# A change to a kernel

A Trainium2 kernel in raw Bass. Each change is traced through the code before it is run; then its result is given, and at the end why.

## The inputs

From the reference program:

~~~python
D_MODEL = 1024
BATCH = 1
SEQ = 1024
DEPTH = 1
DEC_BATCH = 8
DEC_SEQ = 4
PAST_LEN = 4096
PAGE_SIZE = 128
HEAD_DIM = 64
ATT_HEADS = 8
ATT_KV_HEADS = 2
ATT_REP = ATT_HEADS // ATT_KV_HEADS
CMP_BLOCK = 32
CMP_STRIDE = 16
CMP_HIDDEN = 64
SEL_BLOCK = 64
SEL_TOPN = 16
WINDOW = 512
SEL_Q_BLOCK = 64
WIN_Q_BLOCK = 128
N_BUCKETS = 32
MAX_DISTANCE = 128
SSD_HEADS = 8
SSD_HEAD_DIM = 64
SSD_GROUPS = 2
SSD_REP = SSD_HEADS // SSD_GROUPS
SSD_STATE = 64
SSD_CONV = 4
SSD_CHUNK = 128
D_ATT = ATT_HEADS * HEAD_DIM
D_SSD = SSD_HEADS * SSD_HEAD_DIM
D_MIX = D_ATT + D_SSD
D_KV = ATT_KV_HEADS * HEAD_DIM
D_CONV = D_SSD + 2 * SSD_GROUPS * SSD_STATE
D_FF = ((8 * D_MODEL // 3 + 255) // 256) * 256
OFF_KV = D_ATT
OFF_GATE = OFF_KV + 6 * D_KV
OFF_Z = OFF_GATE + 3 * ATT_HEADS
OFF_XBC = OFF_Z + D_SSD
OFF_DT = OFF_XBC + D_CONV
D_IN = OFF_DT + SSD_HEADS
RMS_EPS = 1e-6
SEL_FORCE = 1e30
kernel_name = 'hymba_nsa_ssd_step'
~~~

The reference program's inputs, by name, type and shape:

~~~text
x_prompt: float32 [1, 1024, 1024]
x_sample: float32 [8, 4, 1024]
cache_k_cmp: float32 [1, 320, 128, 2, 64]
cache_v_cmp: float32 [1, 320, 128, 2, 64]
cache_k_sel: float32 [1, 320, 128, 2, 64]
cache_v_sel: float32 [1, 320, 128, 2, 64]
cache_k_win: float32 [1, 8, 512, 2, 64]
cache_v_win: float32 [1, 8, 512, 2, 64]
state_conv: float32 [1, 8, 3, 768]
state_ssm: float32 [1, 8, 8, 64, 64]
page_table: int32 [8, 32]
norm_mix: float32 [1, 1024]
w_in: float32 [1, 1024, 2592]
q_norm: float32 [1, 64]
k_norm: float32 [1, 64]
cmp_pe: float32 [1, 2, 32, 64]
cmp_w1: float32 [1, 2, 32, 64, 64]
cmp_w2: float32 [1, 2, 64, 64]
rel_bias: float32 [32, 8]
conv_w: float32 [1, 4, 768]
conv_b: float32 [1, 768]
dt_bias: float32 [1, 8]
a_log: float32 [1, 8]
d_skip: float32 [1, 8]
ssd_norm: float32 [1, 512]
w_out: float32 [1, 1024, 1024]
norm_ffn: float32 [1, 1024]
w_gate: float32 [1, 1024, 2816]
w_up: float32 [1, 1024, 2816]
w_down: float32 [1, 2816, 1024]
~~~

## The kernel

This version passes the check below. Parts that the changes do not touch are left out, as marked.

~~~python
import math
from collections import deque, namedtuple
from contextlib import ExitStack, contextmanager
import numpy as np
import concourse.bass as bass
from concourse import mybir
from concourse.alu_op_type import AluOpType as ALU
ACT = mybir.ActivationFunctionType
AX = mybir.AxisListType
F32 = mybir.dt.float32
U32 = mybir.dt.uint32
I32 = mybir.dt.int32
# ... lines 13 to 90 left out
def stage(nc, names):
    with ExitStack() as ctx:
        found = {}
        nums = []
        for name in names.split():
            count = 1
            if "*" in name:
                name, count = name.split("*")
            sems = [ctx.enter_context(nc.semaphore(f"{name}_{i}")) for i in range(int(count))]
            nums += [x.num for x in sems]
            found[name] = sems[0] if count == 1 else sems
        yield named(**found)
        with nc.Block() as block:
            @block.sync
            def _(sp):
                nums.sort()
                first = 0
                for i in range(1, len(nums) + 1):
                    if i == len(nums) or nums[i] != nums[i - 1] + 1:
                        sp.sem_clear(range(nums[first], nums[i - 1] + 1))
                        first = i
# ... lines 112 to 145 left out
def stage_project(nc, io, m):
# ... lines 147 to 190 left out
    ut_0 = b_("u_whole", [P, KT, P])
# ... lines 192 to 242 left out
    with stage(nc, "x_loaded*3 raw_landed*3 first_landed*3 w_first w_hi w_ready x_root x_scaled x_turned u_whole u_hi u_ready projected taken_a "
                   "taken_v squared summed rooted turned_back copied_back stored*2 stored_v kept consts_in rest_in gains_in gains_turned gains_ready warmed pages_in "
                   "filled bias_mm bias_row bias_stored page_float page_row padded tapped conv_done silu_done "
# ... lines 246 to 248 left out
        def landed(q):
# ... lines 250 to 279 left out
        with nc.Block() as block:
            @block.sync
            def _(sp):
# ... lines 283 to 287 left out
                def load_w(b, half):
# ... lines 289 to 292 left out
                    for col, width in blocks[b][2]:
                        src = io.w_in[0, 512 * half:512 * (half + 1), col:col + width].rearrange("(k p) c -> p k c", p=P)
                        sp.dma_start(raw_of(q)[:, :, at:at + width], src).then_inc(landed(q), 16)
# ... lines 296 to 386 left out
            def _(pe):
                def turn_x(j):
                    r = rows[j]
                    pe.wait_ge(s.x_scaled, j + 1)
                    if j >= 1:
                        pe.wait_ge(s.u_whole, 2 * j)
# ... lines 393 to 527 left out
            def _(act):
# ... lines 529 to 535 left out
                def u_hi(j):
                    for h in range(2):
                        act.wait_ge(s.u_whole, 2 * j + h + 1)
                        nc.scalar.activation(u[:, HI, 4 * h:4 * h + 4, j * P:j * P + rows[j]],
                                             ut_of(j)[:, 4 * h:4 * h + 4, 0:rows[j]], ACT.Copy).then_inc(s.u_hi, 1)
                def w_hi(b, half):
                    q = 2 * b + half
                    before = 0 if q < RAW_RING else RAW_RING + q % RAW_RING
                    act.wait_ge(landed(q), 16 * sum(len(blocks[y // 2][2]) for y in range(before if before else q, q + 1, RAW_RING)))
# ... lines 545 to 547 left out
                    nc.scalar.activation(wp[:, b % W_RING, HI, 4 * half:4 * half + 4, 0:width],
                                         raw_of(q)[:, :, 0:width], ACT.Copy).then_inc(s.w_hi, 1)
# ... lines 550 to 609 left out
                def copy_back(b, i):
# ... lines 611 to 621 left out
                    elif kind[b] == SMALL:
# ... lines 623 to 625 left out
                    elif which in (3, 5):
# ... lines 627 to 646 left out
                w_hi(0, 0)
                statistics(2)
                u_hi(0)
                w_hi(0, 1)
                u_hi(1)
                w_hi(1, 0)
                u_hi(2)
                w_hi(1, 1)
                statistics(3)
                w_hi(2, 0)
                w_hi(2, 1)
                statistics(4)
                u_hi(3)
                statistics(5)
                u_hi(4)
                for i, (b, p) in enumerate(items):
# ... lines 663 to 666 left out
                    if i < 4:
                        u_hi(5 + i)
# ... lines 669 to 680 left out
                    for b2 in range(W_RING, len(blocks)):
                        if last_item[b2 - W_RING] == i:
                            w_hi(b2, 0)
                            w_hi(b2, 1)
# ... lines 685 to 691 left out
                    if SOFTPLUS + 2 <= i < SOFTPLUS + 8:
                        b2 = i - SOFTPLUS - 2
                        act.wait_ge(s.conv_done, 2 * (b2 + 1))
                        nc.scalar.activation(m.xc[:, b2, :], m.xc[:, b2, :], ACT.Silu).then_inc(s.silu_done, 1)
                roots(N - 1)
            @block.gpsimd
            def _(pool):
                def w_lo(b):
                    width = sum(y[1] for y in blocks[b][2])
                    for half in range(2):
                        q = 2 * b + half
                        pool.wait_ge(s.w_hi, q + 1)
                        low = wp[:, b % W_RING, LO, 4 * half:4 * half + 4, 0:width]
                        if kind[b] == SMALL:
                            low = wp[:, b % W_RING, HI, 4 * half:4 * half + 4, width:2 * width]
                        nc.gpsimd.tensor_tensor(low, raw_of(q)[:, :, 0:width],
                                                wp[:, b % W_RING, HI, 4 * half:4 * half + 4, 0:width].bitcast(F32),
                                                ALU.subtract).then_inc(s.w_ready, 1)
                def keep_tail(b):
                    pool.wait_ge(s.tapped, b + 1)
                    nc.gpsimd.tensor_copy(tail[:, b, 24:27], ev[:, slot_of[b], 3 + SEQ - 3:3 + SEQ])
                    nc.gpsimd.tensor_copy(tail[:, b, 0:24].rearrange("p (b t) -> p b t", b=DB),
                                          raws[:, b, :, DS:DS + 3]).then_inc(s.tail_kept, 1)
                nc.gpsimd.memset(warm[:, :], 1.0).then_inc(s.warmed, 1)
                nc.gpsimd.memset(hid[:, :, :, :], 0.0)
                for k in range(EV_RING):
                    y = nc.gpsimd.memset(ev[:, k, 0:3], 0.0)
                y.then_inc(s.padded, 1)
                for b in range(1, W_RING):
                    w_lo(b)
                for b in range(W_RING, len(blocks)):
                    if b - W_RING < 6:
                        keep_tail(b - W_RING)
                    w_lo(b)
            @block.vector
            def _(dve):
# ... lines 728 to 734 left out
                def make_u(j):
                    r = rows[j]
                    for h in range(2):
# ... lines 738 to 740 left out
                        nc.vector.tensor_tensor(ut_of(j)[:, 4 * h:4 * h + 4, 0:r], four((TA, TB)[h], r),
                                                gains[:, 4 * h:4 * h + 4].unsqueeze(2).broadcast_to([P, 4, r]),
                                                ALU.mult).then_inc(s.u_whole, 1)
                def u_lo(j):
                    r = slice(j * P, j * P + rows[j])
                    for h in range(2):
                        dve.wait_ge(s.u_hi, 2 * j + h + 1)
                        nc.vector.tensor_tensor(u[:, LO, 4 * h:4 * h + 4, r], ut_of(j)[:, 4 * h:4 * h + 4, 0:rows[j]],
                                                u[:, HI, 4 * h:4 * h + 4, r].bitcast(F32), ALU.subtract).then_inc(s.u_ready, 1)
                def w_lo_first(half):
                    dve.wait_ge(s.w_hi, half + 1)
# ... lines 752 to 959 left out
def stage_ssd(nc, io, m):
# ... lines 961 to 1004 left out
    with stage(nc, "cmp_loaded padded zeroed db_ready sums_ready sums_taken ex_ready s0_turned s0_taken cm_ready cpad_ready diag_ready bm_ready "
# ... lines 1006 to 1297 left out
            def _(sp):
                for kv in range(2):
                    for j in range(2):
                        src = io.cmp_w1[0, kv, 16 * j:16 * (j + 1), :, :].rearrange("(q s) d h -> (s d) q h", s=2)
                        sp.dma_start(w.w1[:, kv, :, j, :], src).then_inc(s.cmp_loaded, 16)
                for b in range(0, DB, 2):
                    sp.wait_ge(s.out_taken, b + 2)
                    for i in range(4):
                        sp.dma_start(hd(io.s_ssm)[:, b:b + 2, i, :], hout[:, b:b + 2, i % 2, i // 2, :]
                                     ).then_inc(m.ssd_stored, 16)
                sp.wait_ge(s.out_taken, DB + 1)
                for i in range(4):
                    sp.dma_start(hd(io.p_ssm)[:, 0, i, :], hout[:, DB, i % 2, i // 2, :]).then_inc(m.ssd_stored, 16)
                sp.wait_ge(s.cmp_loaded, 16 * 4)
# ... lines 1312 to 1314 left out
def stage_prompt_attention(nc, io, m):
# ... lines 1316 to 1373 left out
    with stage(nc, "gates_out gates_in tables q_loaded*2 q_split zeroed table_in*2 scored prepared exp_done rated scaled turned copied_v copied_a weighted o_taken dve_c pool_c") as s:
        def copied(engine, F):
            engine.wait_ge(s.copied_a if by_act[F] else s.copied_v, copies_before[F])
        with nc.Block() as block:
# ... lines 1378 to 1411 left out
            def _(pe):
# ... lines 1413 to 1429 left out
                def turn(v, f):
                    t, g, rp = units[v]
                    F = first_fill[v] + f
                    if F >= 3:
                        copied(pe, F - 3)
# ... lines 1435 to 1441 left out
                def weigh(v, f):
                    t, g, rp = units[v]
                    F = first_fill[v] + f
                    copied(pe, F)
# ... lines 1446 to 1466 left out
            def copy(engine, v, f):
                F = first_fill[v] + f
# ... lines 1469 to 1483 left out
            def _(act):
                def exps(u, i):
                    t, g, rp = units[u]
                    n, branch, r = 4 * u + i, i // 2, i % 2
                    act.wait_ge(s.prepared, n + 1)
                    br, ring = (SEL, psel) if branch == 0 else (WINB, pwc)
                    p = ring[:, u % RING_P, r, 0:keys_of(t, branch)]
                    x = nc.scalar.activation(p, p, ACT.Exp, scale=-1.0, bias=negmax[:, u, r, br:br + 1],
                                             accum_out=sums[:, u, r, br:br + 1])
                    if branch == 1:
                        p = pwc[:, u % RING_P, r, CC:CC + cmp_keys(t)]
                        x = nc.scalar.activation(p, p, ACT.Exp, scale=-1.0, bias=negmax[:, u, r, CMP:CMP + 1],
                                                 accum_out=sums[:, u, r, CMP:CMP + 1])
                    x.then_inc(s.exp_done, 1)
                for u in range(U + BEHIND):
                    for i in range(4):
                        if u >= BEHIND:
                            for f in share(u - BEHIND, i):
                                if by_act[first_fill[u - BEHIND] + f]:
                                    copy(act, u - BEHIND, f)
                        if u < U:
                            exps(u, i)
# ... lines 1506 to 1619 left out
def sample_chunks():
    comp = lambda us: [("comp", u, sh, h) for u in us for sh in range(2) for h in range(2)]
# ... lines 1622 to 1628 left out
        _, u, sh, h = chunk
# ... lines 1630 to 1636 left out
def sample_attention(nc, io, m, w):
# ... lines 1638 to 1657 left out
    with stage(nc, "zeroed q_placed turned copied_v copied_a used grouped w2_in win_k_in win_v_in shifted added hidden_done projected "
# ... lines 1659 to 1661 left out
        def copied(engine, f):
# ... lines 1663 to 1670 left out
        with nc.Block() as block:
# ... lines 1672 to 1704 left out
            def _(pool):
                nc.gpsimd.memset(w.w2[:, :, :], 0.0)
                nc.gpsimd.memset(w.hid[:, 255:256], 0.0)
                nc.gpsimd.memset(w.pc[:, 255:256], 0.0)
                nc.gpsimd.memset(w.imp[:, 0:257:256], 0.0)
                nc.gpsimd.memset(w.score[:, SCORES - 1:SCORES], 2e30)
                nc.gpsimd.memset(w.q[:, :, :, :], 0.0).then_inc(s.zeroed, 1)
                for n, chunk in list(enumerate(chunks))[EARLY:]:
                    if n >= RING:
                        kind, hb, h, sh = chunks[n - RING][:4]
                        if kind == "comp":
                            pool.wait_ge(s.grouped, 4 * hb + 2 * h + sh + 1)
                        elif kind == "keys":
                            pool.wait_ge(s.turned, at["keys", hb, 4 * h + 2 * sh + 1, chunks[n - RING][4]] + 1)
                        else:
                            used(pool, "weights", hb, 4 * h + 2 * sh + 1)
                    gather(nc, io, m, n, chunk)
            @block.tensor
            def _(pe):
                def turn(f):
                    if f >= n_fills:
                        return
                    if f >= 3:
                        copied(pe, f - 3)
# ... lines 1729 to 1735 left out
                    elif kind == "keys":
# ... lines 1737 to 1740 left out
                    elif kind == "kc":
                        pe.wait_ge(s.k_normed, hb + 1)
                        pieces = [(w.kraw[:, hb, (4 * i + j) * P:(4 * i + j + 1) * P], P) for j in range(4)]
                    elif kind == "win":
                        pe.wait_ge(s.win_k_in, 16 * (hb + 1))
                        pieces = [(w.wk[:, i, j * P:(j + 1) * P], P) for j in range(4)]
                    elif i < 8:
                        pe.wait_ge(s.s_exp, 4 * hb + i // 2 + 1)
                        pieces = [(w.ss[:, DS + (4 * i + k) * P:DS + (4 * i + k + 1) * P], P) for k in range(4)]
                    elif i == 8:
# ... lines 1751 to 1759 left out
                def compress(f, u, q):
                    copied(pe, f)
                    if q == 0:
                        if u == 11:
                            pe.wait_ge(s.w_taken, 1)
                        elif u == 12:
                            pe.wait_ge(s.s_taken, 4)
                        elif u >= 2:
# ... lines 1768 to 1782 left out
                def score_compressed(f, hb):
                    copied(pe, f - 1)
                    copied(pe, f)
# ... lines 1786 to 1802 left out
                def score(f, hb, j):
                    for b in range(B4):
                        copied(pe, f - 3 + b)
                    if j < 2:
                        pe.wait_ge(s.added, 2 * (10 + j) if hb == 0 else 32)
                    elif j < 6:
# ... lines 1809 to 1815 left out
                def score_window(f, hb):
                    for b in range(B4):
                        copied(pe, f - 3 + b)
# ... lines 1819 to 1831 left out
                def weigh(f, hb, i):
                    copied(pe, f)
# ... lines 1834 to 1853 left out
                for f, fill in enumerate(order):
# ... lines 1855 to 1857 left out
                    elif kind == "kc" and i == 1:
                        score_compressed(f, x)
                    elif kind == "keys" and fill[3] == 3:
                        score(f, x, i)
                    elif kind == "win" and i == 3:
                        score_window(f, x)
                    elif kind == "weights":
# ... lines 1865 to 2176 left out
def stage_finish_mixer(nc, io, m):
# ... lines 2178 to 2195 left out
    with stage(nc, "o_loaded x_loaded*3 w_hi w_split w_split_pool turned mT_hi mT_ready mixed h_ready h_stored h_normed "
                   "h_turned u_whole u_sum u_hi u_split h_root h_rstd act_c h_early") as s:
        with nc.Block() as block:
            @block.sync
            def _(sp):
                def store(j):
                    sp.wait_ge(s.h_ready, 2 * j + 2)
                    sp.dma_start(hp[:, j, :] if j < NT else io.h_dram[SEQ:TOK, :], m.mix[0:rows[j], j, :]
                                 ).then_inc(s.h_early if j < 2 else s.h_stored, 16)
                for j in range(n):
                    if j >= 3:
                        sp.wait_ge(s.h_turned, 2 * (j - 2))
                    sp.dma_start(x[0:rows[j], j % 3, :], xp[:, j, :] if j < NT else
                                 io.x_sample.rearrange("b t c -> (b t) c")).then_inc(s.x_loaded[j % 3], 16)
                    if j == 0:
                        for k in range(W_OUT_EARLY, KT):
                            sp.dma_start(raw[:, k, :], io.w_out[0, k * P:(k + 1) * P, :]).then_inc(m.w_out_in[k], 16)
                        sp.wait_ge(m.o_stored, 16 * 2)
                        for g in range(NG):
                            rows_of_g = bass.AP(m.os_dram.tensor, g * (16 * P + HD), [[32 * P, DB], [REP * P, DS], [P, REP], [1, HD]])
                            sp.dma_start(m.mix[0:NS, NT, g * REP * HD:(g + 1) * REP * HD], rows_of_g).then_inc(s.o_loaded, 16)
                    if j >= 3:
                        store(j - 3)
                store(n - 3)
                sp.wait_ge(s.h_early, 32)
                sp.wait_ge(s.h_stored, 16 * (n - 4))
                sp.dma_start(m.gate_raw[:, :, :], io.w_gate.rearrange("o (c p) f -> p (o c) f", p=P)[:, :, 0:2 * P]
                             ).then_inc(m.gate_in, 16)
                for j in range(n - 2, n):
                    store(j)
                sp.wait_ge(s.h_stored, 16 * (n - 2))
            @block.scalar
            def _(act):
# ... lines 2229 to 2243 left out
                for k in range(KT):
# ... lines 2245 to 2248 left out
                    nc.scalar.activation(wo[:, HI, k, :], raw[:, k, :], ACT.Copy, scale=gain).then_inc(s.w_hi, 1)
                for j in range(n + 1):
                    if j + 1 < n:
                        mix_hi(j + 1)
                    if j >= 1:
                        i = j - 1
                        statistics(i)
                        for p in {5: range(7)}.get(i, ()):
                            act.wait_ge(s.u_sum, 5)
                            x_hi = m.u[0, PRODUCTS[p], HI]
                            nc.scalar.activation(x_hi[:, :, :], m.u_whole[0, PRODUCTS[p]][:, :, :], ACT.Copy).then_inc(s.u_hi, 1)
            @block.tensor
            def _(pe):
# ... lines 2262 to 2267 left out
                def w_out_split(k):
# ... lines 2269 to 2271 left out
                    else:
                        pe.wait_ge(s.w_split, k + 1 - by_pool)
# ... lines 2274 to 2279 left out
                def turn_h(j):
                    pe.wait_ge(s.h_normed, j + 1)
                    if j >= 1:
                        pe.wait_ge(s.u_whole, 2 * j)
# ... lines 2284 to 2307 left out
            def _(pool):
                for k in SPLIT_BY_POOL:
                    pool.wait_ge(s.w_hi, k + 1)
                    nc.gpsimd.tensor_tensor(wo[:, LO, k, :], raw[:, k, :], wo[:, HI, k, :].bitcast(F32),
                                            ALU.subtract).then_inc(s.w_split_pool, 1)
            @block.vector
            def _(dve):
# ... lines 2315 to 2320 left out
                for k in range(KT):
# ... lines 2322 to 2325 left out
                    dve.wait_ge(s.w_hi, k + 1)
# ... lines 2327 to 2331 left out
                    x_.then_inc(s.w_split, 1)
                for j in range(n + 1):
                    if j + 1 < n:
                        mix_lo(j + 1)
                    if j >= 1:
# ... lines 2337 to 2345 left out
                        nc.vector.reciprocal(ss[0:r, 4 + i % 2:5 + i % 2], ss[0:r, 2 + i % 2:3 + i % 2]).then_inc(s.h_rstd, 1)
                        dve.wait_ge(s.h_rstd, i + 1)
                        nc.vector.tensor_scalar(x[0:r, i % 3, :], m.mix[0:r, i, :], ss[0:r, 4 + i % 2:5 + i % 2], None,
                                                ALU.mult).then_inc(s.h_normed, 1)
                        for h in range(2):
                            dve.wait_ge(s.h_turned, 2 * i + h + 1)
                            if h == 1 and i == 4:
                                dve.wait_ge(s.h_early, 32)
                            for q in range(i * P // QUARTER, (i * P + r - 1) // QUARTER + 1):
                                t0, t1 = max(i * P, q * QUARTER), min(i * P + r, (q + 1) * QUARTER)
                                x_part = nc.vector.tensor_tensor(
                                    m.u_whole[q // 2, U_WHOLE[h, q % 2]][:, :, t0 - q * QUARTER:t1 - q * QUARTER],
                                    four(m.bank[4 + h], r)[:, :, t0 - i * P:t1 - i * P],
                                    m.gffn[:, 4 * h:4 * h + 4].unsqueeze(2).broadcast_to([P, 4, t1 - t0]), ALU.mult)
                            x_part.then_inc(s.u_whole, 1)
                        if i == 4:
                            dve.wait_ge(s.u_whole, 2 * i + 2)
                        for k in {4: range(5)}.get(i, ()):
                            p, a, b, op = U_SUMS[k]
                            if k >= 3:
                                dve.wait_ge(s.u_sum, k)
                            nc.vector.tensor_tensor(m.u_whole[0, p][:, :, :], m.u_whole[0, a][:, :, :], m.u_whole[0, b][:, :, :],
                                                    op).then_inc(s.u_sum, 1)
                        for p in {5: range(3), 6: range(3, 7)}.get(i, ()):
                            dve.wait_ge(s.u_hi, p + 1)
                            lo = m.u[0, PRODUCTS[p], LO]
                            nc.vector.tensor_tensor(lo[:, :, :], m.u_whole[0, PRODUCTS[p]][:, :, :], m.u[0, PRODUCTS[p], HI][:, :, :].bitcast(F32),
                                                    ALU.subtract).then_inc(s.u_split, 1)
FT = DFF // P
QUARTER = TOK // 4
PRODUCTS = (1, 3, 5, 4, 2, 6, 7)
U_WHOLE = {(0, 0): 2, (0, 1): 6, (1, 0): 7, (1, 1): 5}
U_SUMS = ((1, 2, 5, ALU.add), (3, 6, 5, ALU.subtract), (4, 7, 2, ALU.subtract), (6, 2, 6, ALU.add), (7, 7, 5, ALU.add))
W_SUMS = {1: ((0, 0), (1, 1), ALU.add), 5: ((0, 0), (0, 1), ALU.add), 2: ((1, 0), (1, 1), ALU.add),
# ... lines 2380 to 2386 stand in the diff
def place_token_sums(nc, m, u0, u1_low, u1, u1_last):
    kh = KT // 2
    size = kh * QUARTER * 4
    m.u, m.u_whole = {}, {}
    def put(tg, i, part, offset):
        m.u[tg, i, part] = nc.alloc_sbuf_tensor_at(f"u_sum_{tg}_{i}_{part}", [P, kh, QUARTER], F32R, offset=offset)
        if part == LO:
            m.u_whole[tg, i] = nc.alloc_sbuf_tensor_at(f"u_whole_{tg}_{i}", [P, kh, QUARTER], F32, offset=offset)
    for k, i in enumerate(range(1, 8)):
        for part in (HI, LO):
            put(0, i, part, u0 + (2 * k + part) * size)
    for k, i in enumerate((2, 5, 6)):
        put(1, i, LO, u1_low + k * size)
    rest = [(i, part) for i in range(1, 8) for part in (HI, LO) if not (part == LO and i in (2, 5, 6, 7))]
    for k, (i, part) in enumerate(rest):
        put(1, i, part, u1 + k * size)
    put(1, 7, LO, u1_last)
def opening(t):
    return t[0] is None and t[1] == 0
def stage_ffn_up(nc, io, m):
    m.g_rows = nc.alloc_sbuf_tensor_at("g_rows", [P, G_RING, 2, P], F32, offset=m.base_end)
    m.w_down_lo = nc.alloc_sbuf_tensor_at("w_down_lo", [P, FT, DM], F32R, offset=m.base_end + G_RING * 2 * P * 4)
    m.w_down_whole = [nc.alloc_sbuf_tensor_at(f"w_down_whole_{f}", [P, DM], F32, offset=m.base_end + (G_RING * 2 * P + f * DM) * 4)
                      for f in range(FT)]
    m.w_down_at = m.base_end + G_RING * 2 * P * 4 + FT * DM * 4
    wd = io.w_down.rearrange("o (f p) n -> p (o f) n", p=P)
    sides = [io.w_gate.rearrange("o (c p) (f q) -> p (o c) f q", p=P, q=2 * P),
             io.w_up.rearrange("o (c p) (f q) -> p (o c) f q", p=P, q=2 * P)]
    kh = KT // 2
    mid = Region(nc, m.u1_end, m.mix_start)
    top = Region(nc, m.gate_raw_end, m.end)
    up_raw = top("w_up_raw", [P, KT, 2 * P])
    raw = [m.gate_raw, up_raw]
    wp, w_whole = {}, {}
    for n in range(14):
        region = mid if n < 11 else top
        w_whole[n // 7, n % 7] = nc.alloc_sbuf_tensor_at(f"w_whole_{n}", [P, kh, P], F32, offset=region.at + kh * P * 4)
        wp[n // 7, n % 7] = region(f"w_sum_{n}", [P, 2, kh, P], F32R)
    low = Region(nc, m.base_start, m.base_end)
    d1, d2 = low("one_less_five", [P, QUARTER]), low("one_less_two", [P, QUARTER])
    e = mid("silu_gate", [P, 2, 2, 2 * QUARTER])
    s5, s2 = mid("five", [P, QUARTER]), mid("two", [P, QUARTER])
    c12, c21 = low("c_12", [P, QUARTER]), low("c_21", [P, QUARTER])
    pairs = FT // 2
    last = pairs - 1
    banks = ({1: 0, 3: 1, 5: 2, 4: 3, 2: 4, 6: 5, 7: 6}, {1: 7, 3: 2, 5: 0, 4: 3, 2: 1, 6: 4, 7: 5})
    needs = ({1: 10, 3: 11, 5: 14, 4: 13, 2: 15, 6: 16, 7: 8}, {1: 3, 3: 10, 5: 11, 4: 13, 2: 14, 6: 11, 7: 15})
    bank = lambda tg, i: m.bank[banks[tg][i]][:, 0:QUARTER]
    def piece(side, f_k):
        f, k = f_k
        return raw[side][:, kh * k:kh * k + kh, f * P:(f + 1) * P]
    def whole_w(side, p):
        return w_whole[side, p][:, :, :]
    def at(t, mul, add):
        reg, off = t
        v = off * mul + add
        return v if reg is None else reg * mul + v
    def over_pairs(engine, turn):
        turn((None, 0), True)
# ... lines 2446 to 2452 stand in the diff
                def load(t, side):
                    sp.dma_start(raw[side][:, :, :], sides[side][:, :, t, :].rearrange("p c o q -> p (c o) q")
                                 ).then_inc(s.landed[side], 16)
                def store(t, tg):
                    sp.wait_ge(s.g_ready, at(t, 8, 4 * tg + 8))
                    f = slice(2 * t[1], 2 * t[1] + 2) if t[0] is None else bass.ds(t[0] * 2 + 2 * t[1], 2)
                    sp.dma_start(m.g_dram[:, f, 2 * QUARTER * tg:2 * QUARTER * (tg + 1)],
                                 e[:, tg, :, :]).then_inc(m.g_stored[tg], 16)
                def turn(t, more):
                    if more:
                        following = slice(t[1] + 1, t[1] + 2) if t[0] is None else bass.ds(t[0] + t[1] + 1, 1)
                        sp.wait_ge(s.w_split, at(t, 14, 7))
                        load(following, 0)
                        sp.wait_ge(s.w_split, at(t, 14, 14))
                        load(following, 1)
                    store(t, 0)
                    if not more:
                        sp.wait_ge(s.m_done, 28 * pairs - 7)
                        for q in range(G_RING):
                            g, x = TOGETHER[q]
                            sp.dma_start(m.g_rows[:, q, :, :], m.g_dram[:, 2 * g:2 * g + 2, x * P:(x + 1) * P]
                                         ).then_inc(m.g_landed[q], 16)
                        for f in range(W_EARLY):
                            sp.dma_start(m.w_down_whole[f][:, :], wd[:, f, :]).then_inc(m.w_landed[f], 16)
                    else:
                        store(t, 1)
                load(slice(0, 1), 1)
                over_pairs(sp, turn)
            @block.scalar
            def _(act):
                def hi(t, side, p):
                    i = PRODUCTS[p]
                    if i in W_PLAIN:
                        if side == 0 and opening(t):
                            act.wait_ge(m.gate_in, 16)
                        if not opening(t):
                            act.wait_ge(s.landed[side], at(t, 16, 16 * side))
                            act.wait_ge(s.m_done, at(t, 28, 14 * side - 21 + p + 1))
                        elif side == 1:
                            act.wait_ge(s.landed[side], 16)
                        src = piece(side, W_PLAIN[i])
                    else:
                        act.wait_ge(s.w_sum, at(t, 10, 5 * side + [q for q in PRODUCTS if q in W_SUMS].index(i) + 1))
                        src = whole_w(side, p)
                    nc.scalar.activation(wp[side, p][:, HI, :, :], src, ACT.Copy).then_inc(s.w_hi, 1)
                def copy(t, side, tg, i):
                    n = 3 if i == 5 else 5
                    act.wait_ge(s.m_done, at(t, 28, 14 * side + 7 * tg + n))
                    act.wait_ge(s.c_done, at(t, 32, 16 * side + 8 * tg + (10 if i == 5 else 12)))
                    nc.scalar.activation((s5 if i == 5 else s2)[:, :], bank(tg, i), ACT.Copy).then_inc(s.copied, 1)
                def silu(t, tg):
                    act.wait_ge(s.c_done, at(t, 32, 16 + 8 * tg + 8))
# ... lines 2505 to 2514 stand in the diff
                    u_hi(1)
                    copy(t, 0, 0, 5)
                    u_hi(2)
                    u_hi(3)
                    copy(t, 0, 0, 2)
                    for p in range(4, 7):
                        u_hi(p)
                    copy(t, 0, 1, 5)
                    hi(t, 1, 0)
                    hi(t, 1, 1)
                    copy(t, 0, 1, 2)
                    for p in range(2, 4):
                        hi(t, 1, p)
                    silu(t, 0)
                    for p in range(4, 7):
                        hi(t, 1, p)
                    silu(t, 1)
                def turn(t, more):
                    for side in range(2):
                        if side == 0 and opening(t):
                            first_gate(t)
                            continue
                        for tg in range(2):
                            early, late = ((0, 1), (2, 3)) if tg == 0 else ((4,), (5, 6))
                            for ps, i in ((early, 5), (late, 2)):
                                if side == 0 or more:
                                    for p in ps:
                                        hi(t if side == 0 else (t[0], t[1] + 1), 1 - side, p)
                                copy(t, side, tg, i)
                            if side == 0:
                                silu(t, tg)
                for p in range(7):
                    hi((None, 0), 0, p)
                over_pairs(act, turn)
                act.wait_ge(s.g_ready, 8 * pairs + 4)
                act.dma_start(m.g_dram[:, FT - 2:FT, 2 * QUARTER:4 * QUARTER], e[:, 1, :, :]).then_inc(m.g_stored[1], 16)
            @block.tensor
            def _(pe):
                def turn(t):
                    for side in range(2):
                        for tg in range(2):
                            for p, i in enumerate(PRODUCTS):
                                if tg == 0:
                                    pe.wait_ge(s.w_split, t * 14 + 7 * side + p + 1)
                                elif side == 0:
                                    pe.wait_ge(s.u_split, p + 1)
                                pe.wait_ge(s.c_done, t * 32 + 16 * side + 8 * tg + needs[tg][i])
                                for k in range(kh):
                                    for a, b in TERMS:
                                        mm = nc.tensor.matmul(bank(tg, i), wp[side, p][:, a, k, :], m.u[tg, i, b][:, k, :],
                                                              start=(k == 0 and (a, b) == TERMS[0]),
                                                              stop=(k == kh - 1 and (a, b) == TERMS[-1]))
                                mm.then_inc(s.m_done, 1)
# ... lines 2568 to 2579 stand in the diff
                    a, b, op = W_SUMS[PRODUCTS[p]]
                    if side == 0 and opening(t):
                        dve.wait_ge(m.gate_in, 16)
                    else:
                        dve.wait_ge(s.landed[side], at(t, 16, 16 * side))
                    if not opening(t):
                        dve.wait_ge(s.m_done, at(t, 28, 14 * side - 21 + p + 1))
                    nc.vector.tensor_tensor(whole_w(side, p), piece(side, a), piece(side, b), op).then_inc(s.w_sum, 1)
                def w_lo(t, side, p):
                    i = PRODUCTS[p]
                    dve.wait_ge(s.w_hi, at(t, 14, 7 * side + p + 1))
                    src = piece(side, W_PLAIN[i]) if i in W_PLAIN else whole_w(side, p)
                    nc.vector.tensor_tensor(wp[side, p][:, LO, :, :], src, wp[side, p][:, HI, :, :].bitcast(F32),
                                            ALU.subtract).then_inc(s.w_split, 1)
                def weights(t, side):
                    return [lambda f=f, p=p: f(t, side, p) for f, p in
                            ((w_sum, 0), (w_sum, 2), (w_lo, 0), (w_lo, 1), (w_sum, 4), (w_lo, 2), (w_lo, 3),
# ... lines 2597 to 2603 stand in the diff
                    i = PRODUCTS[p]
                    dve.wait_ge(s.u_hi, p + 1)
                    nc.vector.tensor_tensor(m.u[1, i, LO][:, :, :], m.u_whole[1, i][:, :, :],
                                            m.u[1, i, HI][:, :, :].bitcast(F32), ALU.subtract).then_inc(s.u_split, 1)
                def one_set(t, side, tg, work):
                    base = lambda n: at(t, 32, 16 + 16 * side + 8 * tg + n)
                    multiplied = lambda n: dve.wait_ge(s.m_done, at(t, 28, 14 * side + 7 * tg + n))
                    done = lambda n: dve.wait_ge(s.c_done, base(n))
                    scaled = lambda n: dve.wait_ge(s.g_ready, at(t, 8, 4 * tg + 4 + n))
                    def do(n):
                        for step in work[n]:
                            step()
                    def combine(out, x, y, op):
                        nc.vector.tensor_tensor(out, x, y, op).then_inc(s.c_done, 1)
                    def times(n, i, j, x):
                        g = e[:, tg, i, j * QUARTER:(j + 1) * QUARTER]
                        done(n)
                        nc.vector.tensor_tensor(g, g, x, ALU.mult).then_inc(s.g_ready, 1)
                    part = lambda i, j: e[:, tg, i, j * QUARTER:(j + 1) * QUARTER]
                    gate = side == 0
                    copied = lambda n: dve.wait_ge(s.copied, at(t, 8, 4 * side + 2 * tg + n))
                    do(0)
                    copied(1)
                    if gate and not opening(t):
                        dve.wait_ge(m.g_stored[tg], at(t, 16, 0))
                    done(0)
                    dve.wait_ge(s.g_ready, at(t, 8, 4) if gate else at(t, 8, 4 * tg + 4))
                    combine(d1[:, :], bank(tg, 1), s5[:, :], ALU.subtract)
                    combine(part(0, 1) if gate else c12[:, :], bank(tg, 3), s5[:, :], ALU.add)
                    do(1)
                    copied(2)
                    combine(d2[:, :], bank(tg, 1), s2[:, :], ALU.subtract)
                    combine(part(1, 0) if gate else c21[:, :], bank(tg, 4), s2[:, :], ALU.add)
                    done(1)
                    combine(d1[:, :], d1[:, :], bank(tg, 4), ALU.add)
                    done(3)
                    combine(d2[:, :], d2[:, :], bank(tg, 3), ALU.add)
                    if not gate:
                        dve.wait_ge(s.silu_done, at(t, 2, tg + 1))
                        times(2, 0, 1, c12[:, :])
                        times(4, 1, 0, c21[:, :])
                    do(2)
                    multiplied(6)
                    done(6)
                    combine(part(1, 1) if gate else d2[:, :], d2[:, :], bank(tg, 6), ALU.add)
                    do(3)
                    multiplied(7)
                    combine(part(0, 0) if gate else d1[:, :], d1[:, :], bank(tg, 7), ALU.add)
                    if not gate:
                        times(7, 1, 1, d2[:, :])
                        times(8, 0, 0, d1[:, :])
                    do(4)
                def turn(t, more):
                    for side in range(2):
                        w = []
                        if side == 0 or more:
# ... lines 2660 to 2668 stand in the diff
                nc.vector.memset(d1[:, 0:1], 0.0).then_inc(s.c_done, 16)
                nc.vector.memset(d2[:, 0:1], 0.0).then_inc(s.g_ready, 4)
                for f in weights((None, 0), 0):
                    f()
                over_pairs(dve, turn)
def stage_ffn_down(nc, io, m):
    NC, GR, RG, RR = 512, 2, 4, G_RING
    NGR = FT // GR
    N = 2 * NGR
    sb = Region(nc, m.w_down_at, m.end)
    gr, wlo = m.g_rows, m.w_down_lo
    sample_low = gr[:, 0:4, :, :].rearrange("p a b c -> p (a b c)")
    whi = sb("w_down_hi", [P, FT, DM], F32R)
    gp = sb("g_parts", [P, RG, 2, GR, P], F32R)
    y = sb("y_tile", [P, 2, DM])
    wd = io.w_down.rearrange("o (f p) n -> p (o f) n", p=P)
    yp = io.y_prompt.rearrange("o (n p) c -> p (o n) c", p=P)
    hp = io.h_dram[0:SEQ, :].rearrange("(n p) c -> p n c", p=P)
    ysm = io.y_sample.rearrange("b t c -> (b t) c")
    trips = NT // 2 - 1
    in_turn = [(g, x) for x in range(2) for g in range(NGR)]
    SAMPLE = 2 * (trips + 1)
    def before(q, ring):
        return q - ring if q >= ring else max(k for k in range(N) if k % ring == q) - N
    with stage(nc, "w_hi w_split g_hi g_split used h_loaded*2 y_ready stored*2 sample_low sample_sum") as s:
        def rounds(engine, body):
            body(None, 0, TOGETHER)
            with engine.Fori(0, trips) as t:
                body(t, 1, in_turn)
            body(None, trips + 1, [(g, 0) for g in range(NGR)])
        def value(t, n, mul, add):
            return mul * n + add if t is None else t * mul + (mul * n + add)
        def tile(t, n, x):
# ... lines 2702 to 2712 left out
        def landed(engine, t, n, q):
            each = len(range(q % RR, N, RR))
            engine.wait_ge(m.g_landed[q % RR], value(t, n, 16 * each, 16 * (q // RR + 1)))
        with nc.Block() as block:
            @block.gpsimd
            def _(pool):
                for f in range(W_EARLY, FT):
                    nc.gpsimd.dma_start(m.w_down_whole[f][:, :], wd[:, f, :]).then_inc(m.w_landed[f], 16)
# ... lines 2721 to 2761 left out
            def _(act):
                def body(t, n, groups):
                    for q, (g, x) in enumerate(groups):
                        i = tile(t, n, x)
                        if n == 0 and (g, 0) == (g, x):
                            for f in range(g * GR, (g + 1) * GR):
                                act.wait_ge(m.w_landed[f], 16)
                                if f == 13:
                                    act.wait_ge(m.g_stored[1], 16 * (FT // 2))
                                nc.scalar.activation(whi[:, f, :], m.w_down_whole[f][:, :], ACT.Copy).then_inc(s.w_hi, 1)
                        landed(act, t, n, q)
                        free(act, s.used, t, n, q, RG)
                        nc.scalar.activation(gp[:, q % RG, HI, :, 0:i.rows], gr[:, q % RR, :, 0:i.rows],
                                             ACT.Copy).then_inc(s.g_hi, 1)
                rounds(act, body)
                x = tile(None, trips + 1, 0)
                act.wait_ge(s.used, N * (trips + 1) + NGR)
                for h in range(2):
                    nc.scalar.activation(sample_low[0:NS, h * NC:(h + 1) * NC], m.bank[x.banks[h]][NS:2 * NS, :],
                                         ACT.Copy).then_inc(s.sample_low, 1)
            @block.tensor
            def _(pe):
                def body(t, n, groups):
                    for q, (g, x) in enumerate(groups):
                        i = tile(t, n, x)
                        if n == 0 and x == 0:
                            pe.wait_ge(s.w_split, (g + 1) * GR)
                        pe.wait_ge(s.g_split, value(t, n, N, q + 1))
                        if g == 0 and n >= 1:
                            pe.wait_ge(s.y_ready, 14 if t is None else t * 4 + 2 * x + 2)
                        sample = t is None and n == trips + 1
                        for k in range(GR):
                            f = g * GR + k
                            for h in range(2):
                                cols = slice(h * NC, (h + 1) * NC)
                                if sample:
                                    both = [(2 * NS, whi), (NS, wlo)]
                                    for r, w in both if f == 0 else both[::-1]:
                                        mm = nc.tensor.matmul(m.bank[i.banks[h]][0:r, :], gp[:, q % RG, HI, k, 0:r], w[:, f, cols],
                                                              start=f == 0 and r > NS, stop=f == FT - 1 and r > NS)
                                    continue
                                for pa, pb in TERMS:
                                    mm = nc.tensor.matmul(m.bank[i.banks[h]][0:i.rows, :], gp[:, q % RG, pa, k, 0:i.rows],
                                                          (whi, wlo)[pb][:, f, cols],
                                                          start=(f == 0 and (pa, pb) == TERMS[0]),
                                                          stop=(f == FT - 1 and (pa, pb) == TERMS[-1]))
                        mm.then_inc(s.used, 1)
                rounds(pe, body)
            @block.vector
            def _(dve):
# ... lines 2812 to 2825 left out
                def body(t, n, groups):
                    for q, (g, x) in enumerate(groups):
                        i = tile(t, n, x)
                        if n == 0 and x == 0:
                            for f in range(g * GR, (g + 1) * GR):
                                dve.wait_ge(s.w_hi, f + 1)
                                nc.vector.tensor_tensor(wlo[:, f, :], m.w_down_whole[f][:, :], whi[:, f, :].bitcast(F32),
                                                        ALU.subtract).then_inc(s.w_split, 1)
# ... lines 2834 to 2959 left out
~~~

## The check

Each version is built for the chip and then run in the instruction-level simulator with its race detector on. The run must end, and the outputs must be finite and agree with the reference within bounds. A version can fail by a data race, a semaphore race, a deadlock, NaN or inf, wrong values, a read of memory that it has not written, or a refusal by the build. The simulator fills memory that was never written with NaN and refuses most reads of bytes that still belong to an earlier tile.

## Change 1, to the kernel above

~~~diff
--- before.py
+++ after.py
@@ -2380,7 +2380,6 @@
           6: ((1, 0), (0, 0), ALU.subtract), 7: ((0, 1), (1, 1), ALU.subtract)}
 SUM_AT = {i: k + 1 for k, (i, _, _, _) in enumerate(U_SUMS)}
 W_PLAIN = {3: (0, 0), 4: (1, 1)}
-POOL_SUMS = 3
 G_RING, W_EARLY = 8, 12
 TOGETHER = ([(g, x) for g in range(FT // 2 - 2) for x in range(2)] +
             [(g, x) for x in range(2) for g in range(FT // 2 - 2, FT // 2)])
@@ -2446,7 +2445,7 @@
         with engine.Fori(0, pairs - 2) as t:
             turn((t, 1), True)
         turn((None, last), False)
-    with stage(nc, "landed*2 w_sum w_hi w_split u_sum u_sum_pool u_hi u_split m_done copied c_done silu_done g_ready") as s:
+    with stage(nc, "landed*2 w_sum w_hi w_split u_sum u_hi u_split m_done copied c_done silu_done g_ready") as s:
         with nc.Block() as block:
             @block.sync
             def _(sp):
@@ -2505,10 +2504,8 @@
                     nc.scalar.activation(e[:, tg, :, :], e[:, tg, :, :], ACT.Silu).then_inc(s.silu_done, 1)
                 def u_hi(p):
                     i = PRODUCTS[p]
-                    if i in SUM_AT and SUM_AT[i] <= POOL_SUMS:
-                        act.wait_ge(s.u_sum_pool, SUM_AT[i])
-                    elif i in SUM_AT:
-                        act.wait_ge(s.u_sum, SUM_AT[i] - POOL_SUMS)
+                    if i in SUM_AT:
+                        act.wait_ge(s.u_sum, SUM_AT[i])
                     nc.scalar.activation(m.u[1, i, HI][:, :, :], m.u_whole[1, i][:, :, :], ACT.Copy).then_inc(s.u_hi, 1)
                 def first_gate(t):
                     u_hi(0)
@@ -2568,12 +2565,6 @@
                 with pe.Fori(0, last) as t:
                     turn(t)
                 turn(last)
-            @block.gpsimd
-            def _(pool):
-                for k in range(POOL_SUMS):
-                    i, a, b, op = U_SUMS[k]
-                    nc.gpsimd.tensor_tensor(m.u_whole[1, i][:, :, :], m.u_whole[1, a][:, :, :], m.u_whole[1, b][:, :, :],
-                                            op).then_inc(s.u_sum_pool, 1)
             @block.vector
             def _(dve):
                 def w_sum(t, side, p):
@@ -2597,7 +2588,8 @@
                              (w_sum, 5), (w_sum, 6), (w_lo, 4), (w_lo, 5), (w_lo, 6))]
                 def u_sum(k):
                     i, a, b, op = U_SUMS[k]
-                    dve.wait_ge(s.u_sum_pool, k - 1)
+                    if k >= 3:
+                        dve.wait_ge(s.u_sum, k)
                     nc.vector.tensor_tensor(m.u_whole[1, i][:, :, :], m.u_whole[1, a][:, :, :], m.u_whole[1, b][:, :, :],
                                             op).then_inc(s.u_sum, 1)
                 def u_lo(p):
@@ -2660,9 +2652,9 @@
                             w = weights(t if side == 0 else (t[0], t[1] + 1), 1 - side)
                         plans = [w[:4], w[4:5], w[5:6], w[6:7], []], [w[7:9], w[9:10], w[10:11], w[11:], []]
                         if side == 0 and opening(t):
-                            us = [lambda k=k: u_sum(k) for k in range(POOL_SUMS, 5)]
+                            us = [lambda k=k: u_sum(k) for k in range(5)]
                             ul = [lambda p=p: u_lo(p) for p in range(7)]
-                            plans = ([ul[:1], [us[0], ul[1]], [us[1], ul[2]], ul[3:4], ul[4:5]],
+                            plans = ([us[:2], [ul[0], us[2]], [us[3], ul[1]], [us[4], ul[2]], ul[3:5]],
                                      [ul[5:], w[:4], w[4:7], w[7:9], w[9:]])
                         for tg in range(2):
                             one_set(t, side, tg, plans[tg])
~~~

### Trace

**Step 1. Hunks in order.**
- `POOL_SUMS = 3` goes.
- The semaphore `u_sum_pool` leaves the `stage` list of `stage_ffn_up`.
- ACT's `u_hi(p)` waits on `s.u_sum` at `SUM_AT[i]` for all five summed products.
- The whole `@block.gpsimd` block goes; it wrote `m.u_whole[1, i]` for k = 0, 1, 2.
- DVE's `u_sum(k)` loses its Pool wait and gains `if k >= 3: dve.wait_ge(s.u_sum, k)`.
- The opening plan now holds `us` for `range(5)`, and `plans` for tg 0 is redistributed over the five `do` slots. The tg 1 plan keeps its text.

No PSUM bank, shape or allocation changes.

**Step 2. Who writes each sum?**
`U_SUMS` by k: 0 is 1 = 2+5; 1 is 3 = 6−5; 2 is 4 = 7−2; 3 is 6 = 2+6 in place; 4 is 7 = 7+5 in place. `SUM_AT` gives {1:1, 3:2, 4:3, 6:4, 7:5}. The old wait `SUM_AT[i] - POOL_SUMS` gave 1 and 2 for 6 and 7; the new values are 4 and 5.

The DVE list issues us0, us1 in slot 0, us2 in slot 1, us3 in slot 2 and us4 in slot 3. Each index occurs once and in rising k, so `s.u_sum` reaches k+1 when sum k is done. Only DVE increments it, so no other increment can meet a wait early. `u_sum_pool` was named in `u_hi`, `u_sum`, the Pool block and the list, and all four are altered. Lines after 2834 are left out; the printed lines name `POOL_SUMS` nowhere else.

**Step 3. Do the sources exist at us0?**
Sources 2, 5, 6, 7 are written in `stage_finish_mixer` through `U_WHOLE`, with q//2 = 1. That is an earlier stage and block, also on DVE. us0 carries no wait of its own, so it relies on the stage boundary. In the printed code, these are the same buffers that the removed Pool instructions read from another engine, also with no wait at their head. On DVE there are also the seven `weights((None, 0), 0)` pairs in front, which wait on `w_hi` from ACT. No unwritten name is read: 1, 3, 4 are only written by us0 to us2.

**Step 4. Do the in-place sums overwrite too early?**
us3 writes 6, which us1 reads. Its wait is `u_sum >= 3`, so us0 to us2 are complete. us4 writes 7, which us2 reads; its wait is `u_sum >= 4`. Both overwrites are covered by completion counts, not by queue order. us0, us1 and us2 share only reads, so they need no wait between them.

**Step 5. Does a `u_lo` destroy a source?**
`m.u[1, i, LO]` and `m.u_whole[1, i]` are allocated at one offset, so `u_lo(p)` overwrites the whole value of `PRODUCTS[p]`.
- ul0 kills 1 and ul1 kills 3; no sum reads these.
- ul2 kills 5, which us0, us1 and us4 read. Slot 3 is `[us[4], ul[2]]`, so us4 is ahead.
- ul3 kills 4, no reader among the sums.
- ul4 kills 2, read last by us3 in slot 2; ul4 is in slot 4.
- ul5 and ul6 kill 6 and 7 in tg 1, after all sums.

The close pair is us4 then ul2: ul2 waits `u_hi >= 3`, which says nothing of us4. Both are on DVE. The Trainium skill's VectorE page says the next op does not start until the pipe empties, except that a next op that is not held starts earlier, and calls that no fence for data visibility. Here the hazard is a write after a read, not a read of fresh data, and the page does not say that this is safe. The pair likely holds.

The other side is ACT. `u_hi(2)` reads whole 5 while us4 also reads it, which is harmless, and ul2 waits for `u_hi >= 3`. Each ul_p likewise waits `p + 1`, so ACT has finished reading. ACT's reads of 6 and 7 wait 4 and 5, after the in-place writes.

**Step 6. Can DVE and ACT wait on each other?**
ACT runs `first_gate`: u_hi 0, 1, copy 5, u_hi 2, 3, copy 2, u_hi 4, 5, 6, copy(0,1,5). DVE runs `one_set` for tg 0.
- Slot 0: us0, us1 give `u_sum` 2. ACT passes u_hi(0) at 1 and u_hi(1) at 2. Copy 5 wants `m_done >= 3` and `c_done >= 10`; the memset gave 16, and PE's needs 10, 11, 14 are met by 16.
- DVE `copied(1)` wants 1: met. `done(0)` is 16, `g_ready` is 4: met. Two combines bring `c_done` to 18.
- Slot 1: ul0 wants `u_hi` 1; then us2 gives `u_sum` 3. ACT u_hi(2) is product 5, plain; u_hi(3) is product 4 and wants 3. us2 stands before `copied(2)`, so ACT reaches copy 2 (`m_done >= 5`, needs 13 and 15, met). `copied(2)` passes.
- Combines bring `c_done` to 20, then 21 and 22; `done(1)` is 17, `done(3)` is 19.
- Slot 2: us3 wants 3, met, and ul1 wants `u_hi` 2. `multiplied(6)` needs PE at need 16; `done(6)` is 22.
- Slot 3: us4 wants 4, met by us3; ul2 wants 3. `multiplied(7)` follows, and `c_done` ends at 24.
- Slot 4: ul3 and ul4 want `u_hi` 4 and 5. u_hi(4) is product 2, with no sum wait, right after copy 2.

No wait points to something behind itself.

**Step 7. The turn into tg 1.**
ACT u_hi(5) wants 4 and u_hi(6) wants 5, both given in slots 2 and 3. DVE's slot 0 is `ul[5:]`, wanting 6 and 7. `u_split` then stands at 7. PE at tg 1 wants `u_split >= p + 1` with `c_done` at 8 + needs: 11, 18, 19, 21, 22, 19, 23, all within 24. For copy(0,1,5), `m_done >= 10` needs products 1, 3, 5, whose splits come from ul0 to ul2 in tg 0. `copied` then counts 3, which `at(t, 8, 2 + 1)` asks. The sequence moves on.

**Step 8. Middle and last trips.**
The condition `side == 0 and opening(t)` is false for every t inside `Fori` and for the last, so `us` and `ul` run once. `s.u_sum` stays at 5 and no loop trip names it. Stores, weights and `m_done` counts are untouched.

**Step 9. Operand legality and values.**
The moved instructions are `tensor_tensor` on F32 SBUF tensors of [P, kh, QUARTER], the form us3 and us4 already use on DVE; all start at partition 0, so the two inputs share a quadrant. Add and subtract are fp32 on VectorE, so values agree. Pool has no block here now; no `wait_ge` in this stage waits on it, and its next printed work is the `gpsimd` block in `stage_ffn_down`.

**Step 10. Weighing.**
No cycle, no early overwrite and no missing writer appears. The riskiest new access is us2 now sharing DVE time with ACT's `u_hi`; it closes by `dve.wait_ge(s.u_sum, k)`, by `act.wait_ge(s.u_sum, SUM_AT[i])`, and by us2 standing ahead of `copied(2)`. What remains is the stage boundary. The forecast is a pass.

Verdict before the run: it passes the check (chance of passing: 93 in 100).

### Result

The version passed the check. It also gave the right result on a Trainium2 chip.

## Why change 1 passed

A near version deadlocked:

~~~text
DeadlockException: Deadlock detected!
simulate(): machine quiescent with 6 timeline(s) still parked — deadlock:
  Core 0: ACT waits for DVE, DVE waits for ACT.
  The program has branches, so an instruction said to be still to come may never run.
  Core 0: ACT is stuck at I-14671 (Activation, kernel.py:2509): u_sum_0 (Sem201) is 1 and must be >= 2. DVE I-15818 (TensorTensor, kernel.py:2593) would add 1, but comes 3 instructions after I-15815, where DVE is stuck; 3 more instructions would add to it.
[cut]
~~~

From that version to this one:

~~~diff
--- before.py
+++ after.py
@@ -2655,5 +2655,5 @@
                             us = [lambda k=k: u_sum(k) for k in range(5)]
                             ul = [lambda p=p: u_lo(p) for p in range(7)]
-                            plans = ([us[:1], [us[1], ul[0], us[2]], [us[3], ul[1]], [us[4], ul[2]], ul[3:5]],
+                            plans = ([us[:2], [ul[0], us[2]], [us[3], ul[1]], [us[4], ul[2]], ul[3:5]],
                                      [ul[5:], w[:4], w[4:7], w[7:9], w[9:]])
                         for tg in range(2):
~~~

The tightest place is the cycle between ACT and DVE around `copied(1)` in the opening turn. In `first_gate`, ACT issues `u_hi(0)`, then `u_hi(1)`, and only then `copy(t, 0, 0, 5)`. Product 3 is `PRODUCTS[1]` and `SUM_AT[3]` is 2, so `act.wait_ge(s.u_sum, SUM_AT[i])` holds ACT until two sums are done. DVE waits in `copied(1)` for that copy. The second sum must therefore stand ahead of `copied(1)`, in slot 0, and `us[:2]` puts it there.

The near version has `us[:1]` in slot 0 and `us[1]` in slot 1, behind the wait. Its message fits: `u_sum_0` is 1 and must be >= 2, ACT is stuck, and the DVE TensorTensor I-15818 that would add 1 comes 3 instructions after I-15815, where DVE is stuck. I-15815 is likely at the `copied(1)` wait; the message does not print its line.

The same rule holds one slot later: `u_hi(3)` needs `u_sum` 3 and precedes `copy(t, 0, 0, 2)`, so `us[2]` stands before `copied(2)`. The rule comes from the code's own orders and counts, with the message confirming it.

The trace in hindsight. The forecast was right. Step 6 decided it: it put us0 and us1 in slot 0, gave `u_sum` 2, let `u_hi(1)` pass and so reached the copy that `copied(1)` needs. Step 10 names only us2 ahead of `copied(2)`; us1 ahead of `copied(1)` is of the same kind and is the one the near version broke.

Step 3 is false in "the seven `weights((None, 0), 0)` pairs": the list holds 12 steps, 5 `w_sum` and 7 `w_lo`, and only the `w_lo` steps wait on `w_hi`. Nothing rests on it.

Step 3 also rested on the stage boundary for the sources of us0. The simulator pass settles that for the check, and the chip run gave the right result.

To carry over. When sums move from Pool into a DVE work list, take each DVE wait on an ACT copy and check that every sum ACT needs before that copy is issued on DVE ahead of the wait.
